# A change to a kernel

A Trainium2 kernel in Tile. Each change is traced through the code before it is run; then its result is given, and at the end why.

## The inputs

From the reference program:

~~~python
D_MODEL = 2048
BATCH = 1
SEQ = 256
DEPTH = 1
HEAD_DIM = 128
N_HEADS_A = 8
N_HEADS_B = 8
MIX_WIDTH = (N_HEADS_A + N_HEADS_B) * HEAD_DIM
KV_RANK = 256
IDX_HEADS = 16
IDX_DIM = 64
TOPK_MAX = 256
N_BUCKETS = 32
MAX_DISTANCE = 128
D_FF = 5632
CONV_WIDTH = 3
Q_BLOCK = 128
EPS = 1e-6
COL_SIZES = (
    N_HEADS_A * HEAD_DIM,
    KV_RANK,
    IDX_HEADS * IDX_DIM,
    IDX_DIM,
    IDX_HEADS,
    N_HEADS_B * HEAD_DIM,
    N_HEADS_B * HEAD_DIM,
    N_HEADS_B * HEAD_DIM,
    N_HEADS_B,
)
D_IN = sum(COL_SIZES)
kernel_name = 'hymba_dsa_fox_convffn_layer'
_drawn_inputs = setup_inputs
def setup_inputs(seed: int = 0) -> dict:
    key = jax.random.key(seed)
    ks = jax.random.split(key, 15)
    f32 = jnp.float32
    n = lambda k, s: jax.random.normal(k, s, f32)
    return {
        'x': n(ks[0], (BATCH, SEQ, D_MODEL)),
        'w_in': n(ks[1], (DEPTH, D_MODEL, D_IN)) * D_MODEL ** -0.5,
        'kv_norm_g': 1.0 + 0.02 * n(ks[2], (DEPTH, KV_RANK)),
        'w_uk': n(ks[3], (DEPTH, N_HEADS_A, HEAD_DIM, KV_RANK)) * KV_RANK ** -0.5,
        'w_uv': n(ks[4], (DEPTH, N_HEADS_A, KV_RANK, HEAD_DIM)) * KV_RANK ** -0.5,
        't5_table': 0.5 * n(ks[5], (N_BUCKETS, N_HEADS_A)),
        'fgate_b': 3.0 + 0.1 * n(ks[6], (DEPTH, N_HEADS_B)),
        'w_o': n(ks[7], (DEPTH, MIX_WIDTH, D_MODEL)) * MIX_WIDTH ** -0.5,
        'norm1_g': 1.0 + 0.02 * n(ks[8], (DEPTH, D_MODEL)),
        'norm2_g': 1.0 + 0.02 * n(ks[9], (DEPTH, D_MODEL)),
        'w_up': n(ks[10], (DEPTH, D_MODEL, 2 * D_FF)) * D_MODEL ** -0.5,
        'conv_w': 0.5 * n(ks[11], (DEPTH, CONV_WIDTH, 2 * D_FF)),
        'conv_b': 0.02 * n(ks[12], (DEPTH, 2 * D_FF)),
        'w_down': n(ks[13], (DEPTH, D_FF, D_MODEL)) * D_FF ** -0.5,
        'final_g': 1.0 + 0.02 * n(ks[14], (D_MODEL,)),
    }
def setup_inputs(seed=0):
    import zlib
    import numpy as np
    out = dict(_drawn_inputs(seed))
    spreads = {}
    factors = {'kv_norm_g': 8.0, 'fgate_b': 35.696, 'norm2_g': 4.828, 'conv_b': 4.455, 'final_g': 7.749}
    for name, (base, spread) in spreads.items():
        noise = np.random.default_rng([zlib.crc32(name.encode()), seed]).standard_normal(out[name].shape)
        drawn = base * np.exp(spread * noise) if base else spread * noise
        out[name] = __import__('jax').numpy.asarray(drawn.astype(out[name].dtype))
    for name, factor in factors.items():
        out[name] = (out[name] * factor).astype(out[name].dtype)
    return out
~~~

## The kernel

This version passes the check below.

~~~python
import math
from contextlib import ExitStack
import numpy as np
import concourse.bass as bass
import concourse.tile as tile
from concourse import mybir
from concourse._compat import with_exitstack
from concourse.masks import make_identity
F32 = mybir.dt.float32
F32R = mybir.dt.float32r
AF = mybir.ActivationFunctionType
ALU = mybir.AluOpType
T = 256
DM = 2048
KT = DM // 128
FF = 5632
FT = FF // 128
EPS = 1e-6
BIG = 1e30
HEADS = 8
NB, MAXD = 32, 128
G1, G2, GF, KVG, FB, CW, CB = 0, 16, 32, 48, 50, 51, 51 + 264
NVEC = CB + 88
NG = CW
WB = 4
MANUAL = ("PE",)
L_IX, L_TK = 14000, 5000
L_QK, L_SM, L_TP = 2600, 3200, 1900
@with_exitstack
def layer(ctx: ExitStack, tc: tile.TileContext, xT: bass.AP, vec: bass.AP, onehot: bass.AP,
          table: bass.AP, win: bass.AP, wkv: bass.AP, wo: bass.AP, wup: bass.AP, wdn: bass.AP,
          out: bass.AP):
    nc = tc.nc
    pe, act, dve, pool = nc.tensor, nc.scalar, nc.vector, nc.gpsimd
    PSUM = bass.MemoryType.PSUM
    const = ctx.enter_context(tc.tile_pool(name="const", bufs=1))
    wpool = ctx.enter_context(tc.tile_pool(name="weights", bufs=3))
    tmp = ctx.enter_context(tc.tile_pool(name="tmp", bufs=2))
    psa = ctx.enter_context(tc.tile_pool(name="psa", bufs=3, space=PSUM))
    psb = ctx.enter_context(tc.tile_pool(name="psb", bufs=5, space=PSUM))
    dram = ctx.enter_context(tc.tile_pool(name="dram", bufs=1, space=bass.MemoryType.DRAM))
    if MANUAL:
        ctx.enter_context(tc.manual_schedule(engines={getattr(mybir.EngineType, e) for e in MANUAL}))
    def f32(ap):
        return ap.bitcast(F32)
    vt = const.tile([128, NVEC], F32, name="vt")
    nc.scalar.dma_start(vt[:, :NG], vec[:, :NG])
    x_sb = const.tile([128, KT, T], F32, name="x_sb")
    xg = const.tile([128, KT, 2, T], F32R, name="xg")
    ident = const.tile([128, 128], F32, name="ident")
    ones = const.tile([128, 2], F32, name="ones")
    mhalf = const.tile([128, 2], F32, name="mhalf")
    def split(h, l, src, scale=None):
        if scale is None:
            act.activation(h, src, AF.Copy)
            dve.tensor_sub(l, src, f32(h))
        else:
            act.activation(h, src, AF.Copy, scale=scale)
            dve.scalar_tensor_tensor(l, src, scale, f32(h), op0=ALU.mult, op1=ALU.subtract)
    clock = [0.0]
    queue = []
    def step(job):
        try:
            job[0] = clock[0] + next(job[1])
        except StopIteration:
            queue.remove(job)
    def tick(ns):
        clock[0] += ns
        for job in list(queue):
            if job in queue and job[0] <= clock[0]:
                step(job)
    def later(gen, lag):
        job = [clock[0] + lag, gen]
        queue.append(job)
        return job
    def finish(*jobs):
        for job in jobs or list(queue):
            while job in queue:
                step(job)
    def halves(raw, n):
        for o in range(0, n, 1024):
            m = min(1024, n - o)
            wh = wpool.tile([128, 1024], F32R, name="wh", bufs=WB)
            wl = wpool.tile([128, 1024], F32R, name="wl", bufs=WB)
            split(wh[:, :m], wl[:, :m], raw[:, o:o + m])
            yield wh, wl
    def load(src, n):
        raw = wpool.tile([128, 2048], F32, name="raw")
        nc.sync.dma_start(raw[:, :n], src)
        return list(halves(raw, n))
    def mac(acc, wh, wl, r, first, last):
        pe.matmul(acc, wh, r, start=first, stop=False, skip_group_check=True)
        pe.matmul(acc[:, 0], wl, r[:, 0], start=False, stop=last, skip_group_check=True)
    def evict(acc):
        t = tmp.tile([128, T], F32, name="ev_t")
        act.activation(t, acc[:, 1], AF.Copy)
        return acc[:, 0], t
    def proj(srcs, rhs):
        acc = psa.tile([128, 2, T], F32, name="acc")
        n = sum(s.shape[-1] for s in srcs) // 128
        k = 0
        for s in srcs:
            for wh, wl in load(s, s.shape[-1]):
                for j in range(min(8, n - k)):
                    c = slice(j * 128, j * 128 + 128)
                    mac(acc, wh[:, c], wl[:, c], rhs(k), k == 0, k == n - 1)
                    k += 1
                    tick(325)
        return evict(acc)
    def xrhs(k):
        return xg[:, k]
    def scaled(ev, scale=None):
        a, t = ev
        u = tmp.tile([128, T], F32, name="ev_u", bufs=3)
        dve.tensor_add(u, a, t)
        if scale is not None:
            pool.tensor_mul(u, u, scale)
        return u
    def proj_in(i, scale=None):
        return scaled(proj([win[i]], xrhs), scale)
    def token_scale(sqsums, width):
        ps = psb.tile([128, 512], F32, name="att")
        for tt in range(2):
            for n, q in enumerate(sqsums):
                pe.matmul(ps[:, tt:tt + 1], q[:, tt * 128:tt * 128 + 128], ones[:, 0:1],
                          start=(n == 0), stop=(n == len(sqsums) - 1))
        v = tmp.tile([128, 2], F32, name="ts_v")
        dve.tensor_scalar(v, ps[:, 0:2], 1.0 / width, EPS, op0=ALU.mult, op1=ALU.add)
        r = tmp.tile([128, 2], F32, name="ts_r")
        e = tmp.tile([128, 2], F32, name="ts_e")
        pool.tensor_tensor(r, v, mhalf, op=ALU.pow)
        r2 = tmp.tile([128, 2], F32, name="ts_r2")
        dve.tensor_mul(e, r, r)
        dve.scalar_tensor_tensor(e, v, -0.5, e, op0=ALU.mult, op1=ALU.mult)
        dve.scalar_tensor_tensor(r2, e, 1.5, r, op0=ALU.add, op1=ALU.mult)
        return r2
    def along_free(r):
        ps = psb.tile([128, 512], F32, name="att")
        for tt in range(2):
            pe.matmul(ps[:, tt * 128:tt * 128 + 128], r[:, tt:tt + 1].to_broadcast([128, 128]), ident,
                      start=True, stop=True)
        return ps[:, :T]
    with ExitStack() as mctx:
        mixp = mctx.enter_context(tc.tile_pool(name="mixp", bufs=1))
        mix = mixp.tile([128, 16, 2, T], F32R, name="mix")
        with ExitStack() as actx:
            ap1 = actx.enter_context(tc.tile_pool(name="ap1", bufs=1))
            ap2 = actx.enter_context(tc.tile_pool(name="ap2", bufs=2))
            sq = ap1.tile([128, T], F32, name="sqsum")
            rs1 = ap1.tile([128, 2], F32, name="rs1")
            rb = ap1.tile([128, T], F32, name="rb")
            rbq = ap1.tile([128, T], F32, name="rbq")
            def squares(c):
                s4 = ap1.tile([128, 4, T], F32, name="s4", tag="e0")
                act.activation(s4, x_sb[:, 4 * c:4 * c + 4], AF.Square)
                p4 = sq if c == 0 else tmp.tile([128, T], F32, name="p4", bufs=1)
                dve.tensor_reduce(p4, s4.rearrange("p k t -> p t k"), axis=mybir.AxisListType.X, op=ALU.add)
                if c:
                    pool.tensor_add(sq, sq, p4)
            def norm1():
                yield 700
                dve.tensor_copy(rs1, token_scale([sq], DM))
                yield 1600
                ps = along_free(rs1)
                act.activation(rb, ps, AF.Copy)
                act.activation(rbq, ps, AF.Copy, scale=128.0 ** -0.5)
            accs = [psa.tile([128, 2, T], F32, name="acc") for _ in range(3)]
            accs.append(psb.tile([128, 2, T], F32, name="att"))
            evs = []
            for c in range(4):
                raw = wpool.tile([128, 2048], F32, name="raw")
                if c == 0:
                    for n in range(2):
                        nc.sync.dma_start(x_sb[:, 2 * n:2 * n + 2], xT[:, 2 * n:2 * n + 2])
                        nc.sync.dma_start(raw[:, n * 1024:n * 1024 + 1024], win[0][:, n * 1024:n * 1024 + 1024])
                    nc.sync.dma_start(vt[:, NG:], vec[:, NG:])
                    make_identity(nc, ident)
                    dve.memset(ones, 1.0)
                    dve.memset(mhalf, -0.5)
                else:
                    nc.sync.dma_start(x_sb[:, 4 * c:4 * c + 4], xT[:, 4 * c:4 * c + 4])
                    nc.sync.dma_start(raw, win[c])
                parts = []
                for n, p in enumerate(halves(raw, 2048)):
                    for k in (4 * c + 2 * n, 4 * c + 2 * n + 1):
                        split(xg[:, k, 0], xg[:, k, 1], x_sb[:, k], vt[:, G1 + k:G1 + k + 1])
                    parts.append(p)
                order = [(j, f) for j in range(4) for f in range(4)]
                if c == 3:
                    order = [(j, f) for f in range(4) for j in range(4)]
                    squares(3)
                    later(norm1(), 1300)
                for j, f in order:
                    wh, wl = parts[j // 2]
                    w = slice((j % 2 * 4 + f) * 128, (j % 2 * 4 + f) * 128 + 128)
                    mac(accs[f], wh[:, w], wl[:, w], xg[:, 4 * c + j], c + j == 0, c + j == 6)
                    tick(325)
                    if c == 3 and j == 3:
                        evs.append(evict(accs[f]))
                if c < 3:
                    squares(c)
            finish()
            identr = ap1.tile([128, 128], F32R, name="identr")
            act.activation(identr, ident, AF.Copy)
            tdd = dram.tile([HEADS, 128, 384], F32, name="tdd")
            def t5():
                oh = ap2.tile([NB, 384], F32, name="oh", tag="p")
                nc.scalar.dma_start(oh, onehot)
                tb = ap2.tile([NB, HEADS], F32, name="tb", tag="st")
                nc.scalar.dma_start(tb, table)
                yield 20000
                ps = psb.tile([128, 512], F32, name="att")
                pe.matmul(ps[:HEADS, :384], tb, oh, start=True, stop=True)
                td = ap2.tile([HEADS, 384], F32, name="td", tag="p")
                act.activation(td, ps[:HEADS, :384], AF.Copy)
                nc.scalar.dma_start(tdd[0:HEADS], td[:, None, :].to_broadcast([HEADS, 128, 384]))
            later(t5(), 0)
            s = scaled(evs[0], rb)
            kx = ap1.tile([128, 2, 2, T], F32R, name="kx")
            pool.memset(f32(kx), 0.0)
            split(kx[0:64, 0, 0], kx[0:64, 1, 0], s[0:64])
            nc.scalar.dma_start(f32(kx)[64:128, :, 1], f32(kx)[0:64, :, 0])
            sm = ap1.tile([128, T], F32, name="sm")
            dve.memset(sm, 0.0)
            dve.scalar_tensor_tensor(sm[64:80], s[64:80], 1.0 / 32.0, rb[64:80], op0=ALU.mult, op1=ALU.mult)
            tm = ap1.tile([128, 2, 128], F32, name="tm")
            nhl = ap1.tile([128, 2, T], F32R, name="nhl")
            def gates():
                G = slice(96, 104)
                gw = ap1.tile([128, 5, T], F32, name="gw", tag="e0")
                z, ab, y, y2, pl = (gw[G, n] for n in range(5))
                e = ab
                dve.tensor_scalar(z, s[G], vt[G, FB:FB + 1], None, op0=ALU.add)
                dve.tensor_scalar(y, z, -1.0, None, op0=ALU.mult)
                dve.tensor_tensor(ab, z, y, op=ALU.min)
                act.activation(e, ab, AF.Exp)
                dve.tensor_scalar(y2, e, 2.0, None, op0=ALU.add)
                dve.reciprocal(y, y2)
                dve.tensor_mul(y, y, e)
                dve.tensor_mul(y2, y, y)
                dve.tensor_scalar(pl, y2, 2.0 / 17, 2.0 / 15, op0=ALU.mult, op1=ALU.add)
                for n in (13, 11, 9, 7, 5, 3, 1):
                    dve.tensor_mul(pl, pl, y2)
                    dve.tensor_scalar(pl, pl, 2.0 / n, None, op0=ALU.add)
                dve.tensor_mul(pl, pl, y)
                dve.tensor_scalar(z, z, -1.0, 0.0, op0=ALU.mult, op1=ALU.max)
                dve.tensor_add(pl, pl, z)
                dve.memset(ab, 1.0)
                dve.tensor_tensor_scan(sm[G], ab, pl, 0.0, ALU.mult, ALU.add)
                split(nhl[:, 0], nhl[:, 1], sm)
                yield 12000
                ps = psb.tile([128, 512], F32, name="att")
                for tt in range(2):
                    pe.transpose(ps[:, tt * 128:tt * 128 + 128], sm[:, tt * 128:tt * 128 + 128], ident)
                act.activation(tm, ps[:, :256], AF.Copy)
            later(gates(), 0)
            av = ap1.tile([128, 4, T], F32, name="av", tag="e1")
            csq = [av[:, 2 + rt] for rt in range(2)]
            cT = ap1.tile([128, 2, 2, T], F32R, name="cT")
            for rt in range(2):
                dve.tensor_mul(av[:, rt], scaled(evs[1 + rt]), rb)
                act.activation(csq[rt], av[:, rt], AF.Square)
            def latent():
                r = token_scale(csq, 256)
                yield 1700
                rc = along_free(r)
                for rt in range(2):
                    dve.scalar_tensor_tensor(av[:, rt], av[:, rt], vt[:, KVG + rt:KVG + rt + 1], rc,
                                             op0=ALU.mult, op1=ALU.mult)
                    split(cT[:, rt, 0], cT[:, rt, 1], av[:, rt])
            later(latent(), 4000)
            sc = ap1.tile([128, 384], F32, name="sc")
            def causal(t, fill):
                v = t[:, 128:384].rearrange("p (b j) -> p b j", b=2)
                pool.affine_select(v, v, pattern=[[0, 2], [-1, 128]], compare_op=ALU.is_ge, fill=fill,
                                   base=0, channel_multiplier=1)
            def dots(i, qi):
                for tt in (1, 0):
                    nk = 128 + 128 * tt
                    d = psb.tile([128, 512], F32, name="att")
                    dv = d[:, :2 * nk].rearrange("p (a k) -> p a k", a=2)
                    ts = slice(tt * 128, tt * 128 + 128)
                    pe.matmul(dv, qi[:, 0, ts], kx[:, 0, :, :nk], start=True, stop=False)
                    pe.matmul(dv, qi[:, 0, ts], kx[:, 1, :, :nk], start=False, stop=False)
                    pe.matmul(dv, qi[:, 1, ts], kx[:, 0, :, :nk], start=False, stop=True)
                    rl = ap2.tile([128, 512], F32, name="rl", tag="kk", bufs=4)
                    act.activation(rl[:, :2 * nk], d[:, :2 * nk], AF.Relu)
                    o = sc[:, 0:256] if tt else sc[:, 256:384]
                    for a in range(2):
                        w = tm[:, tt, 64 + 2 * i + a:65 + 2 * i + a]
                        r = rl[:, a * nk:a * nk + nk]
                        if i == 0 and a == 0:
                            dve.tensor_scalar(o, r, w, None, op0=ALU.mult)
                        else:
                            dve.scalar_tensor_tensor(o, r, w, o, op0=ALU.mult, op1=ALU.add)
                yield 0
                if i == 7:
                    causal(sc, -3e38)
                    later(topk(), 1500)
            wk = ap1.tile([128, 384], F32, name="wk")
            m8 = ap1.tile([128, 16], F32, name="m8")
            mb = ap1.tile([128, 384], F32, name="mb")
            def topk():
                for r in range(8):
                    for tt in (1, 0):
                        c = slice(0, 256) if tt else slice(256, 384)
                        src = wk if r else sc
                        dve.max(m8[:, tt * 8:tt * 8 + 8], src[:, c])
                        dve.match_replace(wk[:, c], m8[:, tt * 8:tt * 8 + 8], src[:, c], -3e38)
                    yield L_TK
                dve.tensor_tensor(mb, wk, sc, op=ALU.is_equal)
                dve.tensor_scalar(mb, mb, -BIG, None, op0=ALU.mult)
            def query(i, u):
                qi = ap2.tile([128, 2, T], F32R, name="qk", bufs=4)
                split(qi[:, 0], qi[:, 1], u)
                return qi
            later(dots(0, query(0, scaled(evs[3]))), L_IX)
            for i in range(1, 8):
                later(dots(i, query(i, proj_in(3 + i))), max(2600, L_IX + (2000 - 5200) * i))
            pts = []
            for n in range(2):
                hl = ap1.tile([128, 2, 512], F32R, name=f"pt{n}", tag=f"e{n}")
                pool.memset(f32(hl)[:, :, :128], 0.0)
                pts.append((hl[:, 0], hl[:, 1]))
            count = [0]
            def head(q, k, comb, v, col, slot):
                lg = psb.tile([128, 512], F32, name="att")
                for tt in range(2):
                    ts = slice(tt * 128, tt * 128 + 128)
                    o = lg[:, tt * T:tt * T + T]
                    pe.matmul(o, q[:, 0, ts], k[:, 0], start=True, stop=False)
                    pe.matmul(o, q[:, 0, ts], k[:, 1], start=False, stop=False)
                    pe.matmul(o, q[:, 1, ts], k[:, 0], start=False, stop=True)
                p = ap2.tile([128, 384], F32, name="p")
                st = ap2.tile([128, 8], F32, name="st")
                for i, (o, n, w) in enumerate(((256, 256, 0), (0, 128, 256))):
                    pv = p[:, w:w + n]
                    dve.tensor_tensor_reduce(out=pv, in0=lg[:, o:o + n], in1=comb[:, w:w + n], op0=ALU.add,
                                             op1=ALU.min, scale=-1.0, scalar=3e38, accum_out=st[:, i:i + 1])
                    act.activation(pv, pv, AF.Exp, bias=st[:, i:i + 1], scale=-1.0,
                                   accum_out=st[:, 2 + i:3 + i])
                dve.reciprocal(st[:, 4:6], st[:, 2:4])
                dve.tensor_scalar(p[:, 0:256], p[:, 0:256], st[:, 4:5], None, op0=ALU.mult)
                dve.tensor_scalar(p[:, 256:384], p[:, 256:384], st[:, 5:6], None, op0=ALU.mult)
                yield L_SM
                tp = psb.tile([128, 512], F32, name="att")
                for dst, s_ in ((128, 128), (256, 256), (384, 0)):
                    pe.transpose(tp[:, dst:dst + 128], p[:, s_:s_ + 128], ident)
                ph, pl_ = pts[count[0] % 2]
                count[0] += 1
                split(ph[:, 128:], pl_[:, 128:], tp[:, 128:])
                yield L_TP
                o = psb.tile([128, 512], F32, name="att")
                n = 0
                for kt, w in ((0, 256), (1, 0)):
                    for a, b in ((0, ph), (0, pl_), (1, ph)):
                        pe.matmul(o[:, :T], v[:, a, kt, col:col + 128], b[:, w:w + 256],
                                  start=(n == 0), stop=(n == 5))
                        n += 1
                split(mix[:, slot, 0], mix[:, slot, 1], o[:, :T])
            kva = {}
            def keys_values(pr):
                (wh, wl), = load(wkv[pr], 1024)
                wh, wl = (w.rearrange("p (a m c) -> p a m c", a=2, m=2) for w in (wh, wl))
                yield 3000
                ks = []
                for hh in range(2):
                    c = slice(hh * 128, hh * 128 + 128)
                    o = psb.tile([128, 512], F32, name="att")
                    n = 0
                    for rt in range(2):
                        for w, b in ((wh, 0), (wh, 1), (wl, 0)):
                            pe.matmul(o[:, :T], w[:, 0, rt, c], cT[:, rt, b], start=(n == 0), stop=(n == 5))
                            n += 1
                    t = ap2.tile([128, 2, T], F32R, name="kk", tag="kk", bufs=4)
                    split(t[:, 0], t[:, 1], o[:, :T])
                    ks.append(t)
                    yield 1000
                o = psb.tile([128, 512], F32, name="att")
                for tt in range(2):
                    ts = slice(tt * 128, tt * 128 + 128)
                    n = 0
                    for rt in range(2):
                        for w, b in ((wh, 0), (wh, 1), (wl, 0)):
                            pe.matmul(o[:, tt * T:tt * T + T], cT[:, rt, b, ts], w[:, 1, rt, :],
                                      start=(n == 0), stop=(n == 5))
                            n += 1
                v = ap2.tile([128, 2, 2, 256], F32R, name="v")
                split(v[:, 0], v[:, 1], o.rearrange("p (a c) -> p a c", a=2))
                kva[pr] = (ks, v)
            nxt = 11
            for pr in range(4):
                accs = [psa.tile([128, 2, T], F32, name="acc") for _ in range(2)]
                for half in range(2):
                    for q_, (wh, wl) in enumerate(load(win[nxt + half], 2048)):
                        for j in range(4):
                            k = half * 8 + q_ * 4 + j
                            c = slice(j * 256, j * 256 + 256)
                            for tt in range(2):
                                ts = slice(tt * 128, tt * 128 + 128)
                                a = accs[tt][:, 0]
                                pe.matmul(a, xg[:, k, 0, ts], wh[:, c], start=(k == 0), stop=False)
                                pe.matmul(a, xg[:, k, 0, ts], wl[:, c], start=False, stop=False)
                                pe.matmul(a, xg[:, k, 1, ts], wh[:, c], start=False, stop=(k == KT - 1))
                            tick(650)
                nxt += 2
                v = ap2.tile([128, 2, 2, 256], F32R, name="v")
                for tt in range(2):
                    split(v[:, 0, tt], v[:, 1, tt], accs[tt][:, 0], rs1[:, tt:tt + 1])
                for hh in range(2):
                    h = 2 * pr + hh
                    nk = psb.tile([128, 512], F32, name="att")
                    sel = identr[:, 96 + h:97 + h].to_broadcast([128, 128])
                    pe.matmul(nk[:, :T], sel, nhl[:, 0], start=True, stop=False)
                    pe.matmul(nk[:, :T], sel, nhl[:, 1], start=False, stop=True)
                    cb = ap2.tile([128, 384], F32, name="comb")
                    for tt, w, n in ((1, 0, 256), (0, 256, 128)):
                        dve.tensor_scalar(cb[:, w:w + n], nk[:, :n], tm[:, tt, 96 + h:97 + h], None,
                                          op0=ALU.subtract)
                    causal(cb, -BIG)
                    qk = []
                    for scale in (rbq, rb):
                        qk.append(query(None, proj_in(nxt, scale)))
                        nxt += 1
                    later(head(qk[0], qk[1], cb, v, hh * 128, h), L_QK)
                    if h == 7:
                        kvj = later(keys_values(0), 0)
            jobs = []
            for pr in range(4):
                finish(kvj)
                ks, v = kva[pr]
                if pr < 3:
                    kvj = later(keys_values(pr + 1), 3000)
                for hh in range(2):
                    h = 2 * pr + hh
                    cb = ap2.tile([128, 384], F32, name="comb")
                    for w, n, j in ((0, 256, 0), (256, 128, 128)):
                        nc.scalar.dma_start(cb[:, w:w + n], bass.AP(
                            tensor=tdd.tensor, offset=tdd.offset + h * 128 * 384 + 127 + j,
                            ap=[[383, 128], [1, n]]))
                    pool.tensor_add(cb, cb, mb)
                    q = query(None, proj_in(nxt, rbq))
                    nxt += 1
                    jobs.append(later(head(q, ks[hh], cb, v, hh * 128, 8 + h), L_QK))
            wo_accs = [psa.tile([128, 2, T], F32, name="acc") for _ in range(2)]
            last = []
            for o in range(2):
                for n, (wh, wl) in enumerate(load(wo[o], 2048)):
                    for j in range(8):
                        k, c = 8 * n + j, slice(j * 128, j * 128 + 128)
                        if k >= 13:
                            finish(*jobs[:k - 7])
                        if k < 15:
                            mac(wo_accs[o], wh[:, c], wl[:, c], mix[:, k], k == 0, False)
                            tick(325)
                last.append((wh[:, 896:], wl[:, 896:]))
            finish()
            wo_evs = []
            for o in range(2):
                mac(wo_accs[o], *last[o], mix[:, 15], False, True)
                wo_evs.append(evict(wo_accs[o]))
        ssq = const.tile([128, T], F32, name="ssq")
        def residual(o, ev, first):
            u = scaled(ev)
            x = x_sb[:, o]
            dve.tensor_add(x, x, u)
            q = tmp.tile([128, T], F32, name="p4", bufs=1)
            act.activation(ssq if first else q, x, AF.Square)
            if not first:
                pool.tensor_add(ssq, ssq, q)
        for o in range(16):
            residual(o, wo_evs[o] if o < 2 else proj([wo[o]], lambda k: mix[:, k]), o == 0)
            split(xg[:, o, 0], xg[:, o, 1], x_sb[:, o], vt[:, G2 + o:G2 + o + 1])
    with ExitStack() as fctx:
        fp = fctx.enter_context(tc.tile_pool(name="fp", bufs=1))
        fw = fctx.enter_context(tc.tile_pool(name="fw", bufs=2))
        rb2 = fp.tile([128, T], F32, name="rb2")
        def norm2():
            r = token_scale([ssq], DM)
            yield 1600
            act.activation(rb2, along_free(r), AF.Copy)
        job = later(norm2(), 2600)
        g = fp.tile([128, FT, 2, T], F32R, name="g")
        us = [fp.tile([128, T + 2], F32, name=f"us{n}") for n in range(2)]
        for u in us:
            pool.memset(u[:, 0:2], 0.0)
        for i in range(FT):
            cs = []
            for b in range(2):
                f = 2 * i + b
                ev = proj([wup[f]], xrhs)
                finish(job)
                u = us[f % 2]
                pool.tensor_mul(u[:, 2:], scaled(ev), rb2)
                c = fw.tile([128, T], F32, name=f"conv{b}", bufs=2 - b)
                act.activation(c, u[:, 2:], AF.Identity, scale=vt[:, CW + 3 * f + 2:CW + 3 * f + 3],
                               bias=vt[:, CB + f:CB + f + 1])
                for j in (1, 0):
                    dve.scalar_tensor_tensor(c, u[:, j:j + T], vt[:, CW + 3 * f + j:CW + 3 * f + j + 1], c,
                                             op0=ALU.mult, op1=ALU.add)
                cs.append(c)
            act.activation(cs[0], cs[0], AF.Silu)
            pool.tensor_mul(cs[1], cs[0], cs[1])
            split(g[:, i, 0], g[:, i, 1], cs[1])
        for o in range(15):
            residual(o, proj([wdn[o][:, c:min(c + 2048, FF)] for c in (0, 2048, 4096)], lambda k: g[:, k]), o == 0)
            dve.tensor_scalar(x_sb[:, o], x_sb[:, o], vt[:, GF + o:GF + o + 1], None, op0=ALU.mult)
        acc = psa.tile([128, 2, T], F32, name="acc")[:, 0]
        k = 0
        for c in (0, 2048, 4096):
            n = min(2048, FF - c)
            for wh, wl in load(wdn[15][:, c:c + n], n):
                for j in range(min(8, FT - k)):
                    w = slice(j * 128, j * 128 + 128)
                    pe.matmul(acc, wh[:, w], g[:, k, 0], start=(k == 0), stop=False)
                    pe.matmul(acc, wh[:, w], g[:, k, 1], start=False, stop=False)
                    pe.matmul(acc, wl[:, w], g[:, k, 0], start=False, stop=(k == FT - 1))
                    k += 1
        x = x_sb[:, 15]
        dve.tensor_add(x, acc, x)
        q = tmp.tile([128, T], F32, name="p4", bufs=1)
        act.activation(q, x, AF.Square)
        rb3 = along_free(token_scale([ssq, q], DM))
        dve.tensor_scalar(x, x, vt[:, GF + 15:GF + 16], None, op0=ALU.mult)
        for a, b in ((0, 1), (1, 2), (2, 4), (4, 8), (8, 12), (12, 16)):
            dve.tensor_tensor(x_sb[:, a:b], rb3[:, None, :].to_broadcast([128, b - a, T]), x_sb[:, a:b], op=ALU.mult)
            nc.sync.dma_start(out[:, a:b], x_sb[:, a:b])
def _bucket(n):
    n = np.asarray(n)
    ex = NB // 2
    nf = np.maximum(n, 1).astype(np.float32)
    large = ex + (np.log(nf / np.float32(ex)) / np.float32(math.log(MAXD / ex))
                  * np.float32(NB - ex)).astype(np.int32)
    return np.where(n < ex, n, np.minimum(large, NB - 1))
def _layout(i):
    f = lambda n: np.asarray(i[n])
    asc = np.ascontiguousarray
    def tiles(w, n):
        k, c = w.shape
        return asc(w.reshape(k // 128, 128, c // n, n).transpose(2, 1, 0, 3).reshape(c // n, 128, k // 128 * n))
    def cols(v):
        return v.reshape(-1, 128).T
    w = f("w_in")[0]
    cut = np.cumsum([1024, 256, 1024, 64, 16, 1024, 1024, 1024])
    aq, akv, aiq, aik, aiw, bq, bk, bv, bf = np.split(w, cut, axis=1)
    misc = np.zeros((DM, 128), np.float32)
    misc[:, 0:64], misc[:, 64:80], misc[:, 96:104] = aik, aiw, bf
    bqt, bkt = tiles(bq, 128), tiles(bk, 128)
    bvt = tiles(bv, 256).reshape(4, 128, 2, 2048).transpose(0, 2, 1, 3)
    aiqt = tiles(aiq, 128)
    first = np.concatenate([tiles(misc, 128), tiles(akv, 128), aiqt[:1]])
    first = first.reshape(4, 128, 4, 4, 128).transpose(2, 1, 3, 0, 4).reshape(4, 128, 2048)
    parts = [first, aiqt[1:]]
    for p in range(4):
        parts += [bvt[p], bqt[2 * p:2 * p + 1], bkt[2 * p:2 * p + 1], bqt[2 * p + 1:2 * p + 2], bkt[2 * p + 1:2 * p + 2]]
    parts.append(tiles(aq, 128))
    win = asc(np.concatenate(parts))
    uk = f("w_uk")[0].reshape(4, 2, 128, 2, 128).transpose(0, 4, 3, 1, 2)
    uv = f("w_uv")[0].reshape(4, 2, 2, 128, 128).transpose(0, 3, 2, 1, 4)
    wkv = asc(np.stack([uk, uv], axis=2).reshape(4, 128, 1024))
    wo = f("w_o")[0]
    wo = tiles(np.concatenate([wo[1024:], wo[:1024]]), 128)
    def pairs(a):
        s = a.shape[:-1]
        return np.swapaxes(a.reshape(s + (2, FT, 128)), -3, -2).reshape(s + (2 * FF,))
    wup = tiles(pairs(f("w_up")[0]), 128)
    wdn = tiles(f("w_down")[0], 128)
    vec = np.zeros((128, NVEC), np.float32)
    vec[:, G1:G1 + 16], vec[:, G2:G2 + 16], vec[:, GF:GF + 16] = (
        cols(f("norm1_g")[0]), cols(f("norm2_g")[0]), cols(f("final_g")))
    vec[:, KVG:KVG + 2] = cols(f("kv_norm_g")[0])
    vec[96:104, FB] = f("fgate_b")[0]
    vec[:, CW:CW + 264] = pairs(f("conv_w")[0]).reshape(3, 88, 128).transpose(2, 1, 0).reshape(128, 264)
    vec[:, CB:CB + 88] = cols(pairs(f("conv_b")[0]))
    dist = np.maximum(255 - np.arange(384), 0)
    onehot = (np.arange(NB)[:, None] == _bucket(dist)[None]).astype(np.float32)
    xT = asc(f("x")[0].T.reshape(KT, 128, T).transpose(1, 0, 2))
    return {"xT": xT, "vec": vec, "onehot": onehot, "table": asc(f("t5_table")), "win": win, "wkv": wkv,
            "wo": wo, "wup": wup, "wdn": wdn}
def kernel(**inputs):
    import concourse.bacc as _bacc
    import concourse.tile as _tile
    from concourse.bass_utils import run_bass_kernel_spmd as _run
    arrays = _layout(inputs)
    nc = _bacc.Bacc("TRN2", target_bir_lowering=False, num_devices=1)
    args = [nc.dram_tensor(n, a.shape, mybir.dt.from_np(a.dtype), kind="ExternalInput").ap()
            for n, a in arrays.items()]
    args.append(nc.dram_tensor("out", (128, KT, T), F32, kind="ExternalOutput").ap())
    with _tile.TileContext(nc) as tc:
        layer(tc, *args)
    r = _run(nc, [arrays], core_ids=[0])
    got = r.results[0]["out"]
    return np.ascontiguousarray(got.transpose(2, 1, 0).reshape(1, T, DM))
~~~

## The check

Each version is built for the chip and then run in the instruction-level simulator with its race detector on. The run must end, and the outputs must be finite and agree with the reference within bounds. A version can fail by a data race, a semaphore race, a deadlock, NaN or inf, wrong values, a read of memory that it has not written, or a refusal by the build. The simulator fills memory that was never written with NaN and refuses most reads of bytes that still belong to an earlier tile. Tile gives a tile its slot at its first write; tiles of one tag take their slots in the order in which the code first writes them, while other ready work may be reordered; a deadlock over slots is found when the kernel is built. The race detector takes semaphore waits and drains, with what follows from them, as order. Queue order serves between TensorE's matmuls and transposes, except in the row-tile case below; on another engine it does not order a compute instruction's write after an earlier compute instruction's read, whatever the distance. It also counts as data races, when nothing orders them, two engines on one PSUM bank and 32-partition quadrant, reads included; two matmuls from different row tiles of one tiling mode into one bank and quadrant; and two Pool instructions in which different Q7 cores both read or both write the same 16 partitions, the cores being counted from each operand's start partition. A wait on an engine's compute instruction covers its earlier compute instructions. Most reads of SBUF or PSUM bytes last written under another tensor's name are refused, padding included.

## Change 1, to the kernel above

~~~diff
--- before.py
+++ after.py
@@ -24,7 +24,9 @@
 NG = CW
 WB = 4
 MANUAL = ("PE",)
-L_IX, L_TK = 14000, 5000
+L_RS, L_LA, L_GT, L_N2 = 4000, 5000, 15000, 4500
+L_DT = 3600
+L_IX, L_TK = 17000, 5000
 L_QK, L_SM, L_TP = 2600, 3200, 1900
 @with_exitstack
 def layer(ctx: ExitStack, tc: tile.TileContext, xT: bass.AP, vec: bass.AP, onehot: bass.AP,
@@ -248,7 +250,7 @@
                 dve.memset(ab, 1.0)
                 dve.tensor_tensor_scan(sm[G], ab, pl, 0.0, ALU.mult, ALU.add)
                 split(nhl[:, 0], nhl[:, 1], sm)
-                yield 12000
+                yield L_GT
                 ps = psb.tile([128, 512], F32, name="att")
                 for tt in range(2):
                     pe.transpose(ps[:, tt * 128:tt * 128 + 128], sm[:, tt * 128:tt * 128 + 128], ident)
@@ -262,13 +264,13 @@
                 act.activation(csq[rt], av[:, rt], AF.Square)
             def latent():
                 r = token_scale(csq, 256)
-                yield 1700
+                yield L_RS
                 rc = along_free(r)
                 for rt in range(2):
                     dve.scalar_tensor_tensor(av[:, rt], av[:, rt], vt[:, KVG + rt:KVG + rt + 1], rc,
                                              op0=ALU.mult, op1=ALU.mult)
                     split(cT[:, rt, 0], cT[:, rt, 1], av[:, rt])
-            later(latent(), 4000)
+            later(latent(), L_LA)
             sc = ap1.tile([128, 384], F32, name="sc")
             def causal(t, fill):
                 v = t[:, 128:384].rearrange("p (b j) -> p b j", b=2)
@@ -316,7 +318,7 @@
                 return qi
             later(dots(0, query(0, scaled(evs[3]))), L_IX)
             for i in range(1, 8):
-                later(dots(i, query(i, proj_in(3 + i))), max(2600, L_IX + (2000 - 5200) * i))
+                later(dots(i, query(i, proj_in(3 + i))), max(L_DT, L_IX + (2000 - 5200) * i))
             pts = []
             for n in range(2):
                 hl = ap1.tile([128, 2, 512], F32R, name=f"pt{n}", tag=f"e{n}")
@@ -448,17 +450,20 @@
                 for n, (wh, wl) in enumerate(load(wo[o], 2048)):
                     for j in range(8):
                         k, c = 8 * n + j, slice(j * 128, j * 128 + 128)
-                        if k >= 13:
-                            finish(*jobs[:k - 7])
-                        if k < 15:
+                        if k < 14:
+                            finish(*jobs[:max(0, k - 7)] or [None])
                             mac(wo_accs[o], wh[:, c], wl[:, c], mix[:, k], k == 0, False)
                             tick(325)
-                last.append((wh[:, 896:], wl[:, 896:]))
-            finish()
-            wo_evs = []
-            for o in range(2):
-                mac(wo_accs[o], *last[o], mix[:, 15], False, True)
-                wo_evs.append(evict(wo_accs[o]))
+                last.append((wh, wl))
+            wo_evs = [None] * 2
+            for k in (14, 15):
+                finish(jobs[k - 8])
+                for o, (wh, wl) in enumerate(last):
+                    c = slice((k - 8) * 128, (k - 7) * 128)
+                    mac(wo_accs[o], wh[:, c], wl[:, c], mix[:, k], False, k == 15)
+                    tick(325)
+                    if k == 15:
+                        wo_evs[o] = evict(wo_accs[o])
         ssq = const.tile([128, T], F32, name="ssq")
         def residual(o, ev, first):
             u = scaled(ev)
@@ -477,9 +482,9 @@
         rb2 = fp.tile([128, T], F32, name="rb2")
         def norm2():
             r = token_scale([ssq], DM)
-            yield 1600
+            yield L_RS
             act.activation(rb2, along_free(r), AF.Copy)
-        job = later(norm2(), 2600)
+        job = later(norm2(), L_N2)
         g = fp.tile([128, FT, 2, T], F32R, name="g")
         us = [fp.tile([128, T + 2], F32, name=f"us{n}") for n in range(2)]
         for u in us:
~~~

### Trace

1. The diff, hunk by hunk.
- Constants: new `L_RS`=4000, `L_LA`=5000, `L_GT`=15000, `L_N2`=4500, `L_DT`=3600; `L_IX` 14000 to 17000.
- `gates`: lag before the transposes that write `tm`, 12000 to 15000 (psb tag `att`).
- `latent`: starts after 5000, inner yield 4000 (`ts_*` tags, `att`, `av`, `cT`).
- `dots(i)` lag: `max(3600, 17000 - 3200*i)` (tag `qk`, bufs=4; `tm`, `sc`, `kk`).
- `wo` prologue: k<14 in the first loop, k=14,15 after it; `last` holds whole `wh`,`wl` (bufs 4); finish calls changed; the bare `finish()` is gone.
- `norm2`: start 4500, yield 4000 (`rb2`).

2. Clock. These lags move only the Python trace order, which also fixes PE order under `MANUAL`. Let C be the clock after the first `finish()`. `gates` is queued at C with lag 0, `latent` at C+5000, `dots(0)` at C+17000. Each `proj_in` makes 16 ticks of 325 = 5200, so projection i ends at C+5200i. Outside `finish`, jobs step only on a tick, so at multiples of 325.

3. Is `tm` written before `dots(0)` reads it? `gates` first steps at C+325 and sets its time to C+15325; it fires at tick 48, C+15600, tracing `act.activation(tm, ps[:, :256], AF.Copy)`. `dots(0)` fires at tick 53, C+17225. The write is traced first.

4. Order of `dots`. Due times, 5200i plus lag: i=0 17000; 1: 5200+13800=19000; 2: 10400+10600=21000; 3: 23000; 4: 20800+4200=25000; 5: lag max(3600,1000), 29600; 6: 34800; 7: 40000. They rise, so `if i == 0 and a == 0` initialises `sc` first and `causal(sc, -3e38)` comes after all eight. For i=7 the first step fires near 40300 in the V loop (ticks of 650 from 36400); `yield 0` leaves the tail to the next tick, which queues `topk`.

5. Slot deadlock on `qk` (4 slots)? Query i is written right after projection i. Query 4 is traced at 20800 and needs query 0's slot; `dots(0)` is traced at 17225, within projection 4, so its matmuls precede on PE. Query 5 (26000) needs query 1, read at about 19175. Query 6 (31200) needs query 2, read at 21125; query 7 (36400) needs query 3, read at 23075. The first group-B queries come after 36400+10400+5200=52000, beyond `dots(7)`. Before 17225 queries 0..3 are live (query 3 at 15600): exactly four. The count never reaches five.

6. Tags `e0`, `e1` (bufs=1). `hl` pt0 takes `e0` from `gw`, whose uses are all traced at C+325. pt1 takes `e1` from `av`. `latent` starts at tick 16, C+5200, resumes at 9200, tick 29 (9425), and there ends its use of `av`. The `pts` memsets are traced at 36400, later than both. `cT` is first read in `keys_values`, far later. `ts_r2` (bufs=2) from `latent` is consumed at 9425 with no other `token_scale` between.

7. Does `mb` get written before `pool.tensor_add(cb, cb, mb)`? `topk` is due near 42450, takes 8 steps of 5000 plus rounding and a final step, ending before about 90000. Group B lasts 4×(10400+4×5200)=124800 from 36400, to 161200. The write precedes the read by a wide margin. `t5` (tick 1, then 20325) is unchanged.

8. PSUM `att`, 5 banks. Each moved user (`gates`, `latent`, `dots`, `norm2`) allocates, writes and reads its tile within one generator step, and the readers depend only on work traced earlier. Between steps `latent` holds no PSUM tile. No slot cycle forms from the new times.

9. New finish call, k<14: `finish(*jobs[:max(0, k - 7)] or [None])`. The star applies to the whole `or` expression. For k=0..7 the slice is empty, giving `finish(None)`: `jobs` is `(None,)`, which is truthy, and `while job in queue` is false, so nothing steps. k=8 finishes `jobs[0]`, writer of `mix[:, 8]` (slot `8 + h`); k=13 finishes `jobs[:6]`, including slot 13. Each read of `mix[:, k]` for 8≤k≤13 follows its writer's trace.

10. Slots 0..7 of `mix` come from group-B heads. The last is queued at 161200 and needs 2600+3200+1900 plus rounding; eight group-A projections (41600) follow. `finish(kvj)` steps only its own job. All are traced before `wo`.

11. Tail loop: k=14 runs `finish(jobs[6])`, k=15 `finish(jobs[7])`; a job already finished is not in `queue` and is skipped. `list.remove` and `in` compare by value, but the generator objects differ, so jobs stay distinct. Columns: k=14 gives `slice(768, 896)`, k=15 `slice(896, 1024)`, which are j=6,7 of the second half, where k=8n+j with n=1. `last` holds the n=1 pair as the loop ends. Every k from 0 to 15 is accumulated once per o.

12. Weight slots. o=0 takes two `wh` and two `wl` tiles, o=1 two more: four each against `WB = 4`. o=1's tiles reuse slots of the last `win` projection, already read on PE. No further `load` occurs until the residual loop at o=2, after the tail matmuls; all four `keys_values` were finished at `finish(kvj)` for pr=3. Holding both n=1 pairs therefore fits.

13. Accumulation flags. `wo_accs[o]` is [128,2,256] fp32, 2 KiB, one bank each. The Trainium skill, "PSUM — Partial Sum Buffer", states that a first matmul clears the written bits over its own bank only. `start` is set at k=0 alone and `stop` at k=15; head matmuls interleaved between them target `att` banks. Alternating o=0 and o=1 touches different banks. psa holds two of three slots.

14. `evict` at k=15: two `ev_t` tiles against bufs=2, read in `residual` for o=0,1. The previous `ev_t` users were consumed in `scaled`. ACT reads `acc[:, 1]` after the bank's last matmul through a tracked dependency, while o=1's matmuls write the other bank.

15. Removed `finish()`: what could remain queued? Heads 0..7 of group A are all finished explicitly (0..5 at k=13, 6 and 7 in the tail); `topk`, `t5`, `dots`, `gates`, `latent` ended by steps 3 to 7. Steps of one head stay in order, and `pts` alternates by `count`; each `pts` tile is written in a head's second step and read in its third. Forcing jobs[5] at k=13: head 6 was queued 5200 before head 7, and head 5 10400 before, so head 5 has ended (7700 plus rounding). Head 6 ends near 2500+975 into `wo`; head 7 writes `pts` at about 5800+. The first loops tick 28×325=9100, so head 7 is done or nearly done. No two heads share a `pts` tile at once.

16. `norm2`: due at 4500, fires at tick 14 of the first `proj`; then `finish(job)` runs the rest, so `act.activation(rb2, ...)` is traced before `pool.tensor_mul(u[:, 2:], scaled(ev), rb2)`. `ssq` is complete from the residual loop. PE then waits on the Pool and DVE chain, which needs nothing later.

17. Weighing. No fault was found. The riskiest new access is `tm` read by `dots(0)`, closed by `yield L_GT` firing at C+15600 before `L_IX` at C+17225; next are the `mix[:, 14]` and `mix[:, 15]` reads, closed by `finish(jobs[k - 8])`. The version is expected to pass.

Verdict before the run: it passes the check (chance of passing: 90 in 100).

### Result

The version passed the check.

## Why change 1 passed

A near version read memory that it had not written, or went out of bounds:

~~~text
RuntimeError: Attempt to read data for sbuf tensor tm_370 (id: 56) accessed memory that's uninitialized
~~~

From that version to this one:

~~~diff
--- before.py
+++ after.py
@@ -27,5 +27,5 @@
 L_RS, L_LA, L_GT, L_N2 = 4000, 5000, 15000, 4500
 L_DT = 3600
-L_IX, L_TK = 14000, 5000
+L_IX, L_TK = 17000, 5000
 L_QK, L_SM, L_TP = 2600, 3200, 1900
 @with_exitstack
~~~

The lags move the Python trace order, and Tile draws dependencies from that order, so a read traced before its writer waits for nothing. The tightest pair is `tm`: `gates` writes it with `act.activation(tm, ps[:, :256], AF.Copy)` after `yield L_GT`, and `dots` reads it as `w = tm[:, tt, 64 + 2 * i + a:65 + 2 * i + a]`.

Counted from the first `finish()`, in ticks of 325: `gates` first steps at 325, is due at 15325 and fires at 15600. With `L_IX` = 17000, `dots(0)` fires at 17225, 1625 later. The line `L_IX, L_TK = 17000, 5000` keeps the order.

The near version kept `L_IX` = 14000 beside `L_GT` = 15000. `dots(0)` then fires at 14300, 1300 before the write, and likely its `dve.tensor_scalar(o, r, w, None, op0=ALU.mult)` met the unwritten `tm_370`; the message names the tensor, not the instruction. The original kernel was protected by `yield 12000`, which fires at 12350.

The ordering rule comes from the code's `tick` and `later`; the refusal of the unwritten read comes from the message. Neither version was run on a chip.

The trace in hindsight. Step 3 decided it: the `tm` write at 15600 precedes `dots(0)` at 17225, the pair the near version broke; step 17 ranked it first. One figure in step 15 is false: head 6 ends 2600 into the `wo` loops (7800 after it is queued, less the 5200 of head 7's projection), not near 2500+975; the step's conclusion stands. None rested on left-out lines. Step 15 left head 7 "done or nearly done": it is due at 2600, 3200 and 1900 plus rounding, stepping at 2600, 5850 and 7800 of the 9100 ticked, so `finish(jobs[7])` finds it gone. The pass settles, by the build, the slot counts on `qk`, `wh`, `wl` and `ev_t`, and, for the simulator, that removing the bare `finish()` left no needed job untraced.

To carry over. When a change alters lags in a kernel that defers code through clocked generators, compute the tick at which each deferred writer and its first reader are traced, and confirm the writer still comes first; raising a producer's lag needs its consumer's lag rechecked.
